# A change to a kernel

A Trainium2 kernel in Tile. Each change is traced through the code before it is run; then its result is given, and at the end why.

## The inputs

From the reference program:

~~~python
D_MODEL = 2048
BATCH = 1
SEQ = 512
DEPTH = 1
CHUNK = 64
Q_BLOCK = 2 * CHUNK
POOL_WIDTH = D_MODEL // 2
POOL_WINDOWS = (2, 4, 8, 16)
POOL_GROUPS = len(POOL_WINDOWS)
POOL_GROUP_WIDTH = POOL_WIDTH // POOL_GROUPS
SB_WIDTH = D_MODEL - POOL_WIDTH
SB_HEAD_DIM = 128
SB_HEADS = SB_WIDTH // SB_HEAD_DIM
MIX_WIDTH = POOL_WIDTH + SB_WIDTH
IN_PROJ_WIDTH = POOL_WIDTH + 3 * SB_WIDTH
D_FF = 4 * D_MODEL
DEEPNORM_ALPHA = (2.0 * DEPTH) ** 0.25
DEEPNORM_BETA = (8.0 * DEPTH) ** -0.25
LN_EPS = 1e-5
kernel_name = "hybrid_pool_stickbreaking_deepnorm_block"
_drawn_inputs = setup_inputs
def setup_inputs(seed: int = 0) -> dict:
    key = jax.random.key(seed)
    ks = jax.random.split(key, 16)
    f32 = jnp.float32
    x = jax.random.normal(ks[0], (BATCH, SEQ, D_MODEL), f32)
    ln_in_g = 1.0 + 0.02 * jax.random.normal(ks[1], (D_MODEL,), f32)
    ln_in_b = 0.02 * jax.random.normal(ks[2], (D_MODEL,), f32)
    w_in = jax.random.normal(ks[3], (DEPTH, D_MODEL, IN_PROJ_WIDTH), f32) * D_MODEL ** -0.5
    w_pool = jax.random.normal(ks[4], (DEPTH, POOL_GROUPS, POOL_GROUP_WIDTH, POOL_GROUP_WIDTH), f32) * POOL_GROUP_WIDTH ** -0.5
    pool_scale = 1.0 + 0.02 * jax.random.normal(ks[5], (DEPTH, POOL_GROUPS, POOL_GROUP_WIDTH), f32)
    w_out = jax.random.normal(ks[6], (DEPTH, MIX_WIDTH, D_MODEL), f32) * (MIX_WIDTH ** -0.5 * DEEPNORM_BETA)
    ln1_g = 1.0 + 0.02 * jax.random.normal(ks[7], (DEPTH, D_MODEL), f32)
    ln1_b = 0.02 * jax.random.normal(ks[8], (DEPTH, D_MODEL), f32)
    w_ff1 = jax.random.normal(ks[9], (DEPTH, D_MODEL, D_FF), f32) * D_MODEL ** -0.5
    b_ff1 = 0.02 * jax.random.normal(ks[10], (DEPTH, D_FF), f32)
    w_ff2 = jax.random.normal(ks[11], (DEPTH, D_FF, D_MODEL), f32) * (D_FF ** -0.5 * DEEPNORM_BETA)
    b_ff2 = 0.02 * jax.random.normal(ks[12], (DEPTH, D_MODEL), f32)
    ln2_g = 1.0 + 0.02 * jax.random.normal(ks[13], (DEPTH, D_MODEL), f32)
    ln2_b = 0.02 * jax.random.normal(ks[14], (DEPTH, D_MODEL), f32)
    return {"x": x, "ln_in_g": ln_in_g, "ln_in_b": ln_in_b, "w_in": w_in,
            "w_pool": w_pool, "pool_scale": pool_scale, "w_out": w_out,
            "ln1_g": ln1_g, "ln1_b": ln1_b, "w_ff1": w_ff1, "b_ff1": b_ff1,
            "w_ff2": w_ff2, "b_ff2": b_ff2, "ln2_g": ln2_g, "ln2_b": ln2_b}
def setup_inputs(seed=0):
    import zlib
    import numpy as np
    out = dict(_drawn_inputs(seed))
    spreads = {}
    factors = {'pool_scale': 8.0,
     'ln1_g': 2.709,
     'ln1_b': 2.765,
     'b_ff1': 4.694,
     'b_ff2': 18.186,
     'ln2_g': 7.614,
     'ln2_b': 7.713,
     'ln_in_b': 6.111}
    for name, (base, spread) in spreads.items():
        noise = np.random.default_rng([zlib.crc32(name.encode()), seed]).standard_normal(out[name].shape)
        drawn = base * np.exp(spread * noise) if base else spread * noise
        out[name] = __import__('jax').numpy.asarray(drawn.astype(out[name].dtype))
    for name, factor in factors.items():
        out[name] = (out[name] * factor).astype(out[name].dtype)
    return out
~~~

## The kernel

This version passes the check below.

~~~python
import math
from contextlib import ExitStack
import concourse.bass as bass
import concourse.tile as tile
from concourse import mybir
from concourse.masks import make_identity
from concourse._compat import with_exitstack
F32 = mybir.dt.float32
F32R = mybir.dt.float32r
AF = mybir.ActivationFunctionType
ALU = mybir.AluOpType
P = 128
N = 512
WINDOWS = (2, 4, 8, 16)
PAD = 16
EPS = 1e-5
ALPHA = 2.0 ** 0.25
@with_exitstack
def block_kernel(
    ctx: ExitStack,
    tc: tile.TileContext,
    vecs: bass.AP,
    x: bass.AP,
    ln_in_g: bass.AP,
    ln_in_b: bass.AP,
    w_in: bass.AP,
    w_pool: bass.AP,
    w_out: bass.AP,
    ln1_g: bass.AP,
    ln1_b: bass.AP,
    w_ff1: bass.AP,
    w_ff2: bass.AP,
    b_ff2: bass.AP,
    ln2_g: bass.AP,
    ln2_b: bass.AP,
    out: bass.AP,
):
    nc = tc.nc
    D = x.shape[2]
    S = x.shape[1]
    DFF = w_ff1.shape[2]
    KC = D // P
    NT = S // P
    NQ = D // N
    HEADS = 8
    PW = D // 2
    QK_SCALE = 1.0 / math.sqrt(P)
    x2 = x[0]
    out2 = out[0]
    w_in2, w_out2 = w_in[0], w_out[0]
    w1, w2 = w_ff1[0], w_ff2[0]
    const = ctx.enter_context(tc.tile_pool(name="const", bufs=1))
    slots = ctx.enter_context(tc.tile_pool(name="slots", bufs=1))
    wp = ctx.enter_context(tc.tile_pool(name="wp", bufs=2))
    tmp = ctx.enter_context(tc.tile_pool(name="tmp", bufs=2))
    small = ctx.enter_context(tc.tile_pool(name="small", bufs=2))
    ps_mm = ctx.enter_context(tc.tile_pool(name="ps_mm", bufs=5, space=bass.MemoryType.PSUM))
    ps_aux = ctx.enter_context(tc.tile_pool(name="ps_aux", bufs=3, space=bass.MemoryType.PSUM))
    def slot(i, name, dt=F32R):
        return slots.tile([P, N], dt, tag=f"s{i}", name=name)
    def mm_bank(name):
        return ps_mm.tile([P, N], F32, tag="mm", name=name)
    def aux_bank(name):
        return ps_aux.tile([P, N], F32, tag="aux", name=name)
    def f(ap):
        return ap.bitcast(F32)
    def after(ins, earlier):
        tc.add_manual_dep(ins.ins, earlier.ins.name, mybir.DependencyInfo(
            mybir.DependencyClass.Sync, mybir.DependencyReason.DATA), reason="whole bank")
    def big(i, name):
        return slots.tile([P, 4, N], F32R, tag=f"b{i}", name=name)
    def rows_tile(i, name, dt=F32):
        return slots.tile([P, NQ, N], dt, tag=f"y{i}", name=name)
    xt = [None] * NT
    def load_x(tb, cut=1):
        xt[tb] = rows_tile(tb, f"x_{tb}")
        rows = x2[tb * P:(tb + 1) * P, :].rearrange("p (q n) -> p q n", n=N)
        for q in range(0, NQ, NQ // cut):
            nc.sync.dma_start(xt[tb][:, q:q + NQ // cut, :], rows[:, q:q + NQ // cut, :])
    load_x(0, NQ)
    vecT = const.tile([P, vecs.shape[1]], F32, name="vecT")
    nc.scalar.dma_start(vecT, vecs)
    nc.scalar.preload_act_table(AF.Sqrt)
    load_x(1)
    ident = const.tile([P, P], F32, name="ident")
    make_identity(nc, ident)
    strict_f = tmp.tile([P, PAD + N], F32, tag="full", name="strict_f")[:, :P]
    nc.gpsimd.memset(strict_f, 1.0)
    nc.gpsimd.affine_select(out=strict_f, in_=strict_f, compare_op=ALU.is_gt, fill=0.0,
                            base=0, pattern=[[-1, P]], channel_multiplier=1)
    strict = const.tile([P, P], F32R, name="strict")
    nc.vector.tensor_copy(strict, strict_f)
    ones_f = tmp.tile([P, PAD + N], F32, tag="full", name="ones_f")[:, :P]
    nc.vector.memset(ones_f, 1.0)
    ones = const.tile([P, P], F32R, name="ones")
    nc.vector.tensor_copy(ones, ones_f)
    cmask = const.tile([P, 2 * P], F32, name="cmask")
    nc.gpsimd.memset(cmask, 1.0)
    nc.gpsimd.affine_select(out=cmask, in_=cmask, compare_op=ALU.is_gt, fill=0.0,
                            base=-P, pattern=[[1, 2 * P]], channel_multiplier=-1)
    inv_cnt = const.tile([P, PAD], F32, name="inv_cnt")
    for t in range(PAD):
        nc.gpsimd.memset(inv_cnt[:, t:t + 1], 1.0 / (t + 1))
    eps_t = const.tile([P, 1], F32, name="eps_t")
    nc.vector.memset(eps_t, EPS)
    g_in = vecT[:, 0:KC]
    b_in = vecT[:, KC:2 * KC]
    g_1 = vecT[:, 2 * KC:3 * KC]
    b_1 = vecT[:, 3 * KC:4 * KC]
    p_sc = vecT[:, 4 * KC:4 * KC + 8]
    NF = DFF // P
    b_f1 = vecT[:, 4 * KC + 8:4 * KC + 8 + NF]
    def row_stats(t, name, keep, earlier=None):
        st = small.tile([P, NQ, 6], F32, name=f"st_{name}", tag="st")
        for q in range(NQ):
            bn = nc.vector.bn_stats(st[:, q, :], t[:, q, :])
            if earlier:
                after(bn, earlier)
        return finish_stats(st, name, keep)
    def finish_stats(st, name, keep):
        mv = keep.tile([P, 2], F32, name=f"mv_{name}", tag=f"mv_{name}")
        nc.vector.bn_aggr(mv, st.rearrange("p a b -> p (a b)"))
        v = small.tile([P, 1], F32, name=f"v_{name}", tag="v")
        nc.vector.tensor_scalar_add(v, mv[:, 1:2], EPS)
        sd = small.tile([P, 1], F32, name=f"sd_{name}", tag="sd")
        nc.scalar.activation(sd, mv[:, 1:2], AF.Sqrt, bias=eps_t)
        r = small.tile([P, 1], F32, name=f"r_{name}", tag="r")
        nc.vector.reciprocal(r, sd)
        a = small.tile([P, 1], F32, name=f"a_{name}", tag="a")
        nc.vector.tensor_scalar(a, r, v, r, op0=ALU.mult, op1=ALU.mult)
        nc.vector.tensor_scalar(a, a, -0.5, 1.5, op0=ALU.mult, op1=ALU.add)
        rs = keep.tile([P, 1], F32, name=f"rs_{name}", tag=f"rs_{name}")
        nc.vector.tensor_tensor(rs, r, a, op=ALU.mult)
        return mv[:, 0:1], rs
    GK = 2
    def parts_of(raw, name):
        wh, wl = [], []
        for i in range(GK):
            h = wp.tile([P, N], F32R, tag="wh", bufs=4, name=f"wh_{name}_{i}")
            l = wp.tile([P, N], F32R, tag="wl", bufs=4, name=f"wl_{name}_{i}")
            nc.scalar.copy(h, raw[:, i, :])
            nc.vector.tensor_tensor(l, raw[:, i, :], f(h), op=ALU.subtract)
            wh.append(h)
            wl.append(l)
        return wh, wl
    def weights(src, name):
        raw = wp.tile([P, GK, N], F32, tag="raw", bufs=3, name=f"raw_{name}")
        with tc.high_priority(offset=600):
            nc.sync.dma_start(raw, src)
            return parts_of(raw, name)
    def product(src_of, kcs, xh, xl, names, stationary_w, beside=None):
        banks = [mm_bank(n) for n in names]
        for g in range(0, len(kcs), GK):
            wh, wl = weights(src_of(g), f"{names[0]}_{g}")
            for i in range(GK):
                kc = kcs[g + i]
                first, last = g + i == 0, g + i == len(kcs) - 1
                for j, bank in enumerate(banks):
                    js = slice(j * P, (j + 1) * P)
                    if stationary_w:
                        ops = ((wh[i][:, js], xh[kc]), (wh[i][:, js], xl[kc]), (wl[i][:, js], xh[kc]))
                    else:
                        ops = ((xh[kc][:, js], wh[i]), (xh[kc][:, js], wl[i]), (xl[kc][:, js], wh[i]))
                    for n, (a, b) in enumerate(ops):
                        mm = nc.tensor.matmul(bank, a, b, start=first and n == 0, stop=last and n == 2)
            if beside:
                beside(g // GK, mm)
        return banks
    def cols(w, c0, order=None):
        def src_of(g):
            k0 = (order[g] if order else g) * P
            return w[k0:k0 + GK * P, c0:c0 + N].rearrange("(c p) n -> p c n", p=P)
        return src_of
    def split_from(bank, hi, lo, scale=1.0):
        nc.scalar.activation(hi, bank, AF.Copy, scale=scale)
        nc.vector.scalar_tensor_tensor(lo, bank, scale, f(hi), op0=ALU.mult, op1=ALU.subtract)
    all_kc = list(range(KC))
    def resident(src_of, kcs, dst, name, hi_copy=None, lo_eng=None, between=(), spare=False):
        for g in range(0, len(kcs), GK):
            if spare and 6 <= g < 14:
                raw = [wp.tile([P, N], F32, tag=t, bufs=4, name=f"raw_{name}_{g}_{t}") for t in ("wh", "wl")]
                for i in range(GK):
                    nc.sync.dma_start(raw[i], src_of(g)[:, i, :])
            else:
                raw = wp.tile([P, GK, N], F32, tag="raw", bufs=3, name=f"raw_{name}_{g}")
                nc.sync.dma_start(raw, src_of(g))
                if spare:
                    raw = [raw[:, i, :] for i in range(GK)]
            if g in between:
                load_x(between[g])
            for i, (h, l, r) in enumerate(dst(g, raw)):
                (hi_copy(g + i) if hi_copy else nc.scalar.copy)(h, r)
                (lo_eng or nc.vector).tensor_tensor(l, r, f(h), op=ALU.subtract)
    def each(base, his, los, name):
        def dst(g, raw):
            for i in range(GK):
                his[g + i] = slot(base + 2 * (g + i), f"{name}h{g + i}")
                los[g + i] = slot(base + 2 * (g + i) + 1, f"{name}l{g + i}")
                yield his[g + i], los[g + i], raw[i] if isinstance(raw, list) else raw[:, i, :]
        return dst
    vh, vl = [None] * 2, [None] * 2
    def v_tiles(half):
        vh[half] = rows_tile(2 * half, f"vh{half}", F32R)
        vl[half] = rows_tile(2 * half + 1, f"vl{half}", F32R)
    def v_out(half, tb, bank):
        split_from(bank, vh[half][:, tb, :], vl[half][:, tb, :])
    def v_block(half):
        banks = product(cols(w_in2, PW + 2 * PW + half * N), all_kc, hTh, hTl,
                        [f"v{half}_{tb}" for tb in range(NT)], False)
        v_tiles(half)
        for tb, bank in enumerate(banks):
            v_out(half, tb, bank)
    def rows_first(bank, tb, xh, xl, wh, wl, kcs, earlier=None):
        ts_ = slice(tb * P, (tb + 1) * P)
        last = len(kcs) - 1
        for n, kc in enumerate(kcs):
            nc.tensor.matmul(bank, xh[kc][:, ts_], wh[n], start=n == 0, stop=False)
            nc.tensor.matmul(bank, xl[kc][:, ts_], wh[n], start=False, stop=False)
        for n, kc in enumerate(kcs):
            mm = nc.tensor.matmul(bank, xh[kc][:, ts_], wl[n], start=False, stop=n == last)
            if earlier and n == 6:
                after(mm, earlier)
    def three(bank, a, b, first, last):
        (ah, al), (bh, bl) = a, b
        for n, (l, r) in enumerate(((ah, bh), (ah, bl), (al, bh))):
            mm = nc.tensor.matmul(bank, l, r, start=first and n == 0, stop=last and n == 2)
        return mm
    hTh_t = [big(g, f"hTh{g}") for g in range(4)]
    hTl_t = [big(4 + g, f"hTl{g}") for g in range(4)]
    hTh = [hTh_t[kc // 4][:, kc % 4, :] for kc in range(KC)]
    hTl = [hTl_t[kc // 4][:, kc % 4, :] for kc in range(KC)]
    stats0 = []
    wvh, wvl = [None] * KC, [None] * KC
    v0_banks = []
    done = []
    turned = [[] for _ in range(NT)]
    def norm_in(tb):
        mu, rs = row_stats(xt[tb], f"in{tb}", const, done[min(2 * tb - 1, NQ - 1)] if tb else None)
        done.clear()
        stats0.append((mu, rs))
        ts_ = slice(tb * P, (tb + 1) * P)
        for q in range(NQ):
            xq = xt[tb][:, q, :]
            nc.vector.tensor_scalar(xq, xq, mu, rs, op0=ALU.subtract, op1=ALU.mult)
            pt = aux_bank(f"pt{tb}_{q}").rearrange("p (c t) -> p c t", t=P)
            full = (tmp.tile([P, N], F32, tag="w", bufs=3, name=f"full{tb}_{q}") if q % 2 else
                    tmp.tile([P, PAD + N], F32, tag="full", name=f"full{tb}_{q}")[:, :N]).rearrange(
                "p (c t) -> p c t", t=P)
            for c in range(4):
                kc = 4 * q + c
                tr = nc.tensor.transpose(pt[:, c, :], xq[:, c * P:(c + 1) * P], ident)
            turned[tb].append(tr)
            for c in range(4):
                kc = 4 * q + c
                after(nc.scalar.activation(full[:, c, :], pt[:, c, :], AF.Identity,
                                           scale=g_in[:, kc:kc + 1], bias=b_in[:, kc:kc + 1]), tr)
            nc.vector.tensor_copy(hTh_t[q][:, :, ts_], full)
            done.append(nc.vector.tensor_tensor(hTl_t[q][:, :, ts_], full, f(hTh_t[q][:, :, ts_]), op=ALU.subtract))
    norm_in(0)
    resident(cols(w_in2, 3 * PW), all_kc, each(32, wvh, wvl, "wv"), "wv",
             lambda c: nc.vector.tensor_copy if c == 0 or c % 2 else nc.scalar.copy,
             nc.gpsimd,
             {8: 2, 14: 3}, True)
    norm_in(1)
    for tb in range(NT):
        if 2 <= tb + 1 < NT:
            norm_in(tb + 1)
        bank = mm_bank(f"v0_{tb}")
        rows_first(bank, tb, hTh, hTl, wvh, wvl, all_kc,
                   turned[tb + 1][2] if 2 <= tb + 1 < NT else None)
        v0_banks.append(bank)
    v_tiles(0)
    for tb, bank in enumerate(v0_banks):
        v_out(0, tb, bank)
    mixh, mixl = [None] * KC, [None] * KC
    def qk_src(pair):
        def src_of(g):
            k0 = g * P
            return [w_in2[k0:k0 + GK * P, PW + o + pair * 256:PW + o + pair * 256 + 256].rearrange(
                "(c p) n -> p c n", p=P) for o in (0, PW)]
        return src_of
    def qk_block(pair):
        names = [f"qk{pair}_{j}" for j in range(4)]
        banks = [mm_bank(n) for n in names]
        for g in range(0, KC, GK):
            raw = wp.tile([P, GK, N], F32, tag="raw", bufs=3, name=f"raw_qk{pair}_{g}")
            with tc.high_priority(offset=600):
                for o, s in enumerate(qk_src(pair)(g)):
                    nc.sync.dma_start(raw[:, :, o * 256:(o + 1) * 256], s)
                wh, wl = parts_of(raw, f"qk{pair}_{g}")
            for i in range(GK):
                kc = g + i
                for j, bank in enumerate(banks):
                    js = slice(j * P, (j + 1) * P)
                    ops = ((wh[i][:, js], hTh[kc]), (wh[i][:, js], hTl[kc]), (wl[i][:, js], hTh[kc]))
                    for n, (a, b) in enumerate(ops):
                        nc.tensor.matmul(bank, a, b, start=kc == 0 and n == 0, stop=kc == KC - 1 and n == 2)
        parts = []
        for j, bank in enumerate(banks):
            h = slot(48 + 2 * j, f"qkh{pair}_{j}")
            l = slot(48 + 2 * j + 1, f"qkl{pair}_{j}")
            split_from(bank, h, l, QK_SCALE if j < 2 else 1.0)
            parts.append((h, l))
        return parts
    GROUPS = (((0, 0, 512, 0),), ((1, 128, 384, 0),), ((2, 256, 256, 0), (3, 256, 256, 256)))
    where = {kb: (gi, t0, n, o) for gi, group in enumerate(GROUPS) for kb, t0, n, o in group}
    def sums_after(head, sph, spl, ls):
        l1, l2 = ls[1], ls[2]
        nc.vector.tensor_tensor(l2[:, :256], l2[:, :256], l2[:, 256:], op=ALU.add)
        nc.vector.tensor_tensor(l1[:, P:], l1[:, P:], l2[:, :256], op=ALU.add)
        if head == 7:
            t2, t1l = slot(49, f"t2_{head}"), slot(48, f"t1l{head}")[:, :384]
        else:
            t2 = tmp.tile([P, PAD + N], F32R, tag="full", name=f"t2_{head}")
            t1l = tmp.tile([P, PAD + N], F32R, tag="u", bufs=2, name=f"t1l{head}")[:, :384]
        t2h, t2l = t2[:, :256], t2[:, 256:512]
        t1h = slot(62, f"t1h{head}")[:, :384]
        for h, lo, t in ((t2h, t2l, l2[:, :256]), (t1h, t1l, l1)):
            nc.scalar.copy(h, t)
            nc.vector.tensor_tensor(lo, t, f(h), op=ALU.subtract)
        later = {0: (t1h, t1l, 384), 1: (t2h, t2l, 256), 2: (sph[2][:, 256:], spl[2][:, 256:], 256)}
        sums = []
        for gi, group in enumerate(GROUPS):
            e = aux_bank(f"e{head}_{gi}")
            for kb, t0, n, o in reversed(group):
                nc.tensor.matmul(e[:, o:o + n], strict, sph[gi][:, o:o + n], start=True, stop=False)
                nc.tensor.matmul(e[:, o:o + n], strict, spl[gi][:, o:o + n], start=False, stop=kb == 3)
                if kb < 3:
                    th, tl, n2 = later[kb]
                    nc.tensor.matmul(e[:, o + n - n2:o + n], ones, th, start=False, stop=False)
                    nc.tensor.matmul(e[:, o + n - n2:o + n], ones, tl, start=False, stop=True)
            sums.append(e)
        return sums
    def l_tile(gi, name, head):
        if gi == 2 and head == 7:
            return slot(52, name, F32)
        if gi < 2:
            return slot(62 + gi, name, F32)
        return tmp.tile([P, PAD + N], F32, tag="full", name=name)[:, :N]
    def attention(head, qp, kp):
        half, hh = head // 4, head % 4
        sph, spl, ws, zs, ls = [], [], [], [], []
        for gi, group in enumerate(GROUPS):
            width = group[-1][2] + group[-1][3]
            z = aux_bank(f"z{head}_{gi}")
            for kb, t0, n, o in group:
                ks = slice(kb * P, (kb + 1) * P)
                mm = three(z[:, o:o + n], (kp[0][:, ks], kp[1][:, ks]),
                           (qp[0][:, t0:t0 + n], qp[1][:, t0:t0 + n]), True, True)
            zs.append(z[:, :width])
        for gi, zz in enumerate(zs):
            l = l_tile(gi, f"l{head}_{gi}", head)[:, :zz.shape[1]]
            after(nc.scalar.activation(l, zz, AF.Abs), mm)
            ls.append(l)
        for l in ls:
            ex = nc.scalar.activation(l, l, AF.Exp, scale=-1.0)
        for l in ls:
            after(nc.scalar.activation(l, l, AF.Ln, bias=1.0), ex)
        for gi, group in enumerate(GROUPS):
            zz, l = zs[gi], ls[gi]
            width = zz.shape[1]
            w = tmp.tile([P, N], F32, tag="w", bufs=3, name=f"w{head}_{gi}")[:, :width]
            nc.vector.scalar_tensor_tensor(w, zz, 0.0, l, op0=ALU.min, op1=ALU.subtract)
            nc.vector.scalar_tensor_tensor(l, zz, 0.0, l, op0=ALU.max, op1=ALU.add)
            for kb, t0, n, o in group:
                d = kb * P - t0 + P
                m = slice(o, o + d)
                nc.vector.tensor_tensor(l[:, m], l[:, m], cmask[:, 2 * P - d:], op=ALU.mult)
            h = slot(56 + 2 * gi, f"sph{head}_{gi}")[:, :width]
            lo = slot(57 + 2 * gi, f"spl{head}_{gi}")[:, :width]
            nc.scalar.copy(h, l)
            nc.vector.tensor_tensor(lo, l, f(h), op=ALU.subtract)
            sph.append(h)
            spl.append(lo)
            ws.append(w)
        sums = sums_after(head, sph, spl, ls)
        ah, al = [], []
        for gi, group in enumerate(GROUPS):
            width = group[-1][2] + group[-1][3]
            w = ws[gi]
            nc.vector.tensor_tensor(w, w, sums[gi][:, :width], op=ALU.subtract)
            nc.scalar.activation(w, w, AF.Exp)
            for kb, t0, n, o in group:
                d = kb * P - t0 + P
                m = slice(o, o + d)
                nc.vector.tensor_tensor(w[:, m], w[:, m], cmask[:, 2 * P - d:], op=ALU.mult)
            h = slot(56 + 2 * gi, f"ah{head}_{gi}")[:, :width]
            lo = slot(57 + 2 * gi, f"al{head}_{gi}")[:, :width]
            nc.scalar.copy(h, w)
            nc.vector.tensor_tensor(lo, w, f(h), op=ALU.subtract)
            ah.append(h)
            al.append(lo)
        o_ps = aux_bank(f"o{head}")
        for kb in range(NT):
            gi, t0, n, o = where[kb]
            hs = slice(hh * P, (hh + 1) * P)
            three(o_ps[:, t0:t0 + n], (vh[half][:, kb, hs], vl[half][:, kb, hs]),
                  (ah[gi][:, o:o + n], al[gi][:, o:o + n]), kb == 0, kb == NT - 1)
        c = 8 + head
        mixh[c] = slot(32 + 2 * head, f"mixh{c}")
        mixl[c] = slot(33 + 2 * head, f"mixl{c}")
        split_from(o_ps, mixh[c], mixl[c])
    def pool_block(half):
        banks = product(cols(w_in2, half * N), all_kc, hTh, hTl,
                        [f"p{half}_{j}" for j in range(4)], True)
        yh, yl = [], []
        for j, bank in enumerate(banks):
            win = WINDOWS[half * 2 + j // 2]
            u = tmp.tile([P, PAD + N], F32, tag="u", bufs=2, name=f"u{half}_{j}")
            nc.vector.memset(u[:, :PAD], 0.0)
            nc.scalar.copy(u[:, PAD:], bank)
            s, k, lo0 = u, 1, 0
            while k < win:
                nxt = tmp.tile([P, PAD + N], F32, tag="full", name=f"s{half}_{j}_{k}")
                lo1 = lo0 + k
                nc.vector.tensor_tensor(nxt[:, lo1:], s[:, lo1:], s[:, lo1 - k:PAD + N - k], op=ALU.add)
                s, k, lo0 = nxt, 2 * k, lo1
            y = u[:, PAD:]
            nc.vector.scalar_tensor_tensor(y[:, win:], s[:, PAD + win:], 1.0 / win, y[:, win:],
                                           op0=ALU.mult, op1=ALU.subtract)
            nc.vector.tensor_tensor(s[:, PAD:PAD + win], s[:, PAD:PAD + win], inv_cnt[:, :win], op=ALU.mult)
            nc.vector.tensor_tensor(y[:, :win], s[:, PAD:PAD + win], y[:, :win], op=ALU.subtract)
            if j == 0:
                yh_t = rows_tile(0, f"yh{half}", F32R)
                yl_t = rows_tile(1, f"yl{half}", F32R)
            h, l = yh_t[:, j, :], yl_t[:, j, :]
            nc.scalar.copy(h, y)
            nc.vector.tensor_tensor(l, y, f(h), op=ALU.subtract)
            yh.append(h)
            yl.append(l)
        for gg in range(2):
            g = half * 2 + gg
            raw = tmp.tile([P, 2, 256], F32, tag="w", bufs=3, name=f"rawp{g}")
            nc.sync.dma_start(raw, w_pool[0, g].rearrange("(c p) n -> p c n", p=P))
            if gg == 0:
                wph = slots.tile([P, 4, N], F32R, tag="y2", name=f"wph{half}")
                wpl = slots.tile([P, 4, N], F32R, tag="y3", name=f"wpl{half}")
            wh = wph[:, gg, :].rearrange("p (c n) -> p c n", c=2)
            wl = wpl[:, gg, :].rearrange("p (c n) -> p c n", c=2)
            nc.scalar.copy(wh, raw)
            nc.vector.tensor_tensor(wl, raw, f(wh), op=ALU.subtract)
            for m in range(2):
                pp = aux_bank(f"pp{g}_{m}")
                ms = slice(m * P, (m + 1) * P)
                for cc in range(2):
                    three(pp, (wh[:, cc, ms], wl[:, cc, ms]), (yh[gg * 2 + cc], yl[gg * 2 + cc]),
                          cc == 0, cc == 1)
                c = g * 2 + m
                mixh[c] = slot(48 + 2 * c, f"mixh{c}")
                mixl[c] = slot(49 + 2 * c, f"mixl{c}")
                sc = p_sc[:, c:c + 1]
                nc.scalar.activation(mixh[c], pp, AF.Copy, scale=sc)
                nc.vector.scalar_tensor_tensor(mixl[c], pp, sc, f(mixh[c]), op0=ALU.mult, op1=ALU.subtract)
    for half in range(2):
        if half:
            v_block(half)
        for pair in (2 * half, 2 * half + 1):
            parts = qk_block(pair)
            for i in range(2):
                attention(2 * pair + i, parts[i], parts[2 + i])
    pool_block(0)
    pool_block(1)
    acc_t = [rows_tile(tb, f"acc{tb}") for tb in range(NT)]
    acc = [[acc_t[tb][:, q, :] for q in range(NQ)] for tb in range(NT)]
    st1 = [small.tile([P, NQ, 6], F32, name=f"st1_{tb}", tag=f"st1_{tb}", bufs=1) for tb in range(NT)]
    order = list(range(8, 16)) + list(range(8))
    def residual(tb, q, bank):
        a = acc[tb][q]
        nc.vector.scalar_tensor_tensor(a, a, ALPHA, bank, op0=ALU.mult, op1=ALU.add)
        nc.vector.bn_stats(st1[tb][:, q, :], a)
    gin = {}
    def normed(q, tb, step, mm):
        if not (tb or step):
            gin[q] = [tmp.tile([P, N], F32, tag="w", bufs=3, name=f"{n}in{q}") for n in "gb"]
            nc.sync.dma_start(gin[q][0], ln_in_g[q * N:(q + 1) * N].partition_broadcast(P))
            nc.sync.dma_start(gin[q][1], ln_in_b[q * N:(q + 1) * N].partition_broadcast(P))
        a = acc[tb][q]
        mu, rs = stats0[tb]
        if not step:
            nc.sync.dma_start(a, x2[tb * P:(tb + 1) * P, q * N:(q + 1) * N])
            after(nc.vector.scalar_tensor_tensor(a, a, mu, gin[q][0], op0=ALU.subtract, op1=ALU.mult), mm)
        else:
            after(nc.vector.scalar_tensor_tensor(a, a, rs, gin[q][1], op0=ALU.mult, op1=ALU.add), mm)
    def beside_first(i, mm):
        if i >= 4:
            for step in range(2):
                normed(0, i - 4, step, mm)
    for q in range(NQ - 1):
        banks = product(cols(w_out2, q * N, order), order, mixh, mixl, [f"o{q}_{tb}" for tb in range(NT)], False,
                        beside_first if q == 0 else
                        lambda i, mm: normed(q, i // 2, i % 2, mm))
        for tb, bank in enumerate(banks):
            residual(tb, q, bank)
    woh_t, wol_t = [None] * 4, [None] * 4
    def wo_dst(g, raw):
        if g % 4 == 0:
            woh_t[g // 4] = big(g // 4, f"woh{g // 4}")
            wol_t[g // 4] = big(4 + g // 4, f"wol{g // 4}")
        c = g % 4
        yield woh_t[g // 4][:, c:c + GK, :], wol_t[g // 4][:, c:c + GK, :], raw
    resident(cols(w_out2, (NQ - 1) * N, order), all_kc, wo_dst, "wo")
    w1h, w1l = [None] * KC, [None] * KC
    h1h_t, h1l_t = [None] * 4, [None] * 4
    def half_out(tbs, beside=None):
        banks = [mm_bank(f"o3_{tb}") for tb in tbs]
        for n, kc in enumerate(order):
            for tb, bank in zip(tbs, banks):
                ts_ = slice(tb * P, (tb + 1) * P)
                mm = three(bank, (mixh[kc][:, ts_], mixl[kc][:, ts_]),
                           (woh_t[n // 4][:, n % 4, :], wol_t[n // 4][:, n % 4, :]), n == 0, n == KC - 1)
            if beside and n % 2:
                beside(n // 2, mm)
        for tb, bank in zip(tbs, banks):
            residual(tb, NQ - 1, bank)
    def half_norm(tbs):
        st = [finish_stats(st1[tb], f"n1{tb}", const) for tb in tbs]
        t0 = tbs[0] * P
        for q in range(NQ):
            for tb, (mu, rs) in zip(tbs, st):
                nc.vector.tensor_scalar(acc[tb][q], acc[tb][q], mu, rs, op0=ALU.subtract, op1=ALU.mult)
            if h1h_t[q] is None:
                h1h_t[q] = big(q, f"h1h{q}")
                h1l_t[q] = big(4 + q, f"h1l{q}")
            for c2 in range(0, 4, 2):
                pt = aux_bank(f"pu{t0}_{q}_{c2}").rearrange("p (c t) -> p c t", t=2 * P)
                full = tmp.tile([P, PAD + N], F32, tag="full", name=f"fu{t0}_{q}_{c2}")[:, :N].rearrange(
                    "p (c t) -> p c t", t=2 * P)
                for c in range(2):
                    kc = 4 * q + c2 + c
                    for i, tb in enumerate(tbs):
                        tr = nc.tensor.transpose(pt[:, c, i * P:(i + 1) * P],
                                                 acc[tb][q][:, (c2 + c) * P:(c2 + c + 1) * P], ident)
                for c in range(2):
                    kc = 4 * q + c2 + c
                    after(nc.scalar.activation(full[:, c, :], pt[:, c, :], AF.Identity,
                                               scale=g_1[:, kc:kc + 1], bias=b_1[:, kc:kc + 1]), tr)
                h = h1h_t[q][:, c2:c2 + 2, t0:t0 + 2 * P]
                nc.vector.tensor_copy(h, full)
                nc.vector.tensor_tensor(h1l_t[q][:, c2:c2 + 2, t0:t0 + 2 * P], full, f(h), op=ALU.subtract)
    half_out((0, 1), lambda i, mm: normed(NQ - 1, i // 2, i % 2, mm))
    half_norm((0, 1))
    half_out((2, 3))
    resident(cols(w1, 0), all_kc, each(32, w1h, w1l, "w1"), "w1")
    half_norm((2, 3))
    h1h = [h1h_t[kc // 4][:, kc % 4, :] for kc in range(KC)]
    h1l = [h1l_t[kc // 4][:, kc % 4, :] for kc in range(KC)]
    banks0 = [mm_bank(f"f0_0_{j}") for j in range(4)]
    for t0 in (0, 2 * P):
        ts_ = slice(t0, t0 + 2 * P)
        for kc in range(KC):
            for j, bank in enumerate(banks0):
                js = slice(j * P, (j + 1) * P)
                three(bank[:, ts_], (w1h[kc][:, js], w1l[kc][:, js]), (h1h[kc][:, ts_], h1l[kc][:, ts_]),
                      kc == 0, kc == KC - 1)
    for q in range(NQ):
        gb = tmp.tile([P, N], F32, tag="w", bufs=3, name=f"g1_{q}")
        bb = tmp.tile([P, N], F32, tag="w", bufs=3, name=f"b1_{q}")
        b2 = tmp.tile([P, N], F32, tag="w", bufs=3, name=f"b2_{q}")
        for t, vec in ((gb, ln1_g[0]), (bb, ln1_b[0]), (b2, b_ff2[0])):
            nc.sync.dma_start(t, vec[q * N:(q + 1) * N].partition_broadcast(P))
        nc.vector.scalar_tensor_tensor(b2, bb, ALPHA, b2, op0=ALU.mult, op1=ALU.add)
        for tb in range(NT):
            a = acc[tb][q]
            nc.vector.scalar_tensor_tensor(a, a, ALPHA, gb, op0=ALU.mult, op1=ALU.mult)
            nc.vector.tensor_tensor(a, a, b2, op=ALU.add)
    FS = 8
    NS = NF // FS
    def ff1(s):
        fh, fl = [], []
        base = 32 + (s % 2) * 16
        for blk in range(FS // 4):
            c0 = (s * FS + blk * 4) * P
            if s == 0 and blk == 0:
                banks = banks0
            else:
                banks = product(cols(w1, c0), all_kc, h1h, h1l,
                                [f"f{s}_{blk}_{j}" for j in range(4)], True)
            for j, bank in enumerate(banks):
                i = blk * 4 + j
                ch = s * FS + i
                r = tmp.tile([P, PAD + N], F32, tag="full", name=f"r{s}_{i}")[:, :N]
                nc.scalar.activation(r, bank, AF.Relu, bias=b_f1[:, ch:ch + 1])
                h = slot(base + 2 * i, f"fh{s}_{i}")
                l = slot(base + 2 * i + 1, f"fl{s}_{i}")
                nc.scalar.activation(h, r, AF.Square)
                nc.vector.tensor_tensor(r, r, r, op=ALU.mult)
                nc.vector.tensor_tensor(l, r, f(h), op=ALU.subtract)
                fh.append(h)
                fl.append(l)
        return fh, fl
    def w2_cols(s, q):
        def src_of(g):
            k0 = (s * FS + g) * P
            return w2[k0:k0 + GK * P, q * N:(q + 1) * N].rearrange("(c p) n -> p c n", p=P)
        return src_of
    def ff2(s, fh, fl, qs):
        for q in qs:
            banks = product(w2_cols(s, q), list(range(FS)), fh, fl, [f"g{s}_{q}_{tb}" for tb in range(NT)], False)
            for tb, bank in enumerate(banks):
                nc.vector.tensor_tensor(acc[tb][q], acc[tb][q], bank, op=ALU.add)
    prev = ff1(0)
    for s in range(NS - 1):
        nxt = ff1(s + 1)
        ff2(s, *prev, range(NQ))
        prev = nxt
    s = NS - 1
    fh, fl = prev
    ff2(s, fh, fl, (0, 1))
    w2h, w2l = {}, {}
    def w2_dst(q):
        def dst(g, raw):
            k = (q, g // 4)
            if g % 4 == 0:
                n = (q - 2) * 2 + g // 4
                w2h[k] = big(n, f"w2h{q}_{g}")
                w2l[k] = big(4 + n, f"w2l{q}_{g}")
            c = g % 4
            yield w2h[k][:, c:c + GK, :], w2l[k][:, c:c + GK, :], raw
        return dst
    def bcast(vec, q, name, base):
        t = slot(base, name, F32)
        nc.sync.dma_start(t, vec[q * N:(q + 1) * N].partition_broadcast(P))
        return t
    for q in (2, 3):
        resident(w2_cols(s, q), list(range(FS)), w2_dst(q), f"w2_{q}")
    g2 = [bcast(ln2_g[0], q, f"g2_{q}", 32 + q) for q in range(NQ)]
    b2 = [bcast(ln2_b[0], q, f"bb2_{q}", 36 + q) for q in range(NQ)]
    for tb in range(NT):
        st = small.tile([P, NQ, 6], F32, name=f"st2_{tb}", tag="st")
        for q in range(2):
            nc.vector.bn_stats(st[:, q, :], acc[tb][q])
        for q in (2, 3):
            bank = mm_bank(f"g{s}_{q}_{tb}")
            rows_first(bank, tb, fh, fl, [w2h[q, k // 4][:, k % 4, :] for k in range(FS)],
                       [w2l[q, k // 4][:, k % 4, :] for k in range(FS)], list(range(FS)))
            nc.vector.tensor_tensor(acc[tb][q], acc[tb][q], bank, op=ALU.add)
            nc.vector.bn_stats(st[:, q, :], acc[tb][q])
        mu, rs = finish_stats(st, f"n2{tb}", const)
        for q in range(NQ):
            a = acc[tb][q]
            nc.vector.scalar_tensor_tensor(a, a, mu, g2[q], op0=ALU.subtract, op1=ALU.mult)
            nc.vector.scalar_tensor_tensor(a, a, rs, b2[q], op0=ALU.mult, op1=ALU.add)
            nc.sync.dma_start(out2[tb * P:(tb + 1) * P, q * N:(q + 1) * N], a)
_INS = ['x', 'ln_in_g', 'ln_in_b', 'w_in', 'w_pool', 'w_out', 'ln1_g', 'ln1_b',
        'w_ff1', 'w_ff2', 'b_ff2', 'ln2_g', 'ln2_b']
_VECS = ['ln_in_g', 'ln_in_b', 'ln1_g', 'ln1_b', 'pool_scale', 'b_ff1']
_OUTS = [((1, 512, 2048), 'float32')]
def kernel(**inputs):
    import numpy as _np
    import concourse.bacc as _bacc
    import concourse.tile as _tile
    from concourse import mybir as _mybir
    from concourse.bass_utils import run_bass_kernel_spmd as _run
    nc = _bacc.Bacc("TRN2", target_bir_lowering=False, num_devices=1)
    arrays, args = {}, []
    given = {name: _np.asarray(inputs[name]) for name in _INS}
    vecs = _np.concatenate([_np.asarray(inputs[name]).reshape(-1, P) for name in _VECS]).T
    for name, a in [('vecs', vecs), *given.items()]:
        a = _np.ascontiguousarray(a)
        arrays[f"in_{name}_dram"] = a
        args.append(nc.dram_tensor(f"in_{name}_dram", a.shape, _mybir.dt.from_np(a.dtype), kind="ExternalInput").ap())
    for i, (shape, dtype) in enumerate(_OUTS):
        dt = _mybir.dt.from_np(_np.dtype(dtype))
        args.append(nc.dram_tensor(f"out_{i}_dram", shape, dt, kind="ExternalOutput").ap())
    with _tile.TileContext(nc, schedule_with_timeline_sim=True) as tc:
        block_kernel(tc, *args)
    r = _run(nc, [arrays], core_ids=[0])
    got = tuple(r.results[0][f"out_{i}_dram"] for i in range(len(_OUTS)))
    return got[0]
~~~

## The check

Each version is built for the chip and then run in the instruction-level simulator with its race detector on. The run must end, and the outputs must be finite and agree with the reference within bounds. A version can fail by a data race, a semaphore race, a deadlock, NaN or inf, wrong values, a read of memory that it has not written, or a refusal by the build. The simulator fills memory that was never written with NaN and refuses most reads of bytes that still belong to an earlier tile. Tile gives a tile its slot at its first write; tiles of one tag take their slots in the order in which the code first writes them, while other ready work may be reordered; a deadlock over slots is found when the kernel is built.

## Change 1, to the kernel above

~~~diff
--- before.py
+++ after.py
@@ -49,13 +49,21 @@
     out2 = out[0]
     w_in2, w_out2 = w_in[0], w_out[0]
     w1, w2 = w_ff1[0], w_ff2[0]
-    const = ctx.enter_context(tc.tile_pool(name="const", bufs=1))
-    slots = ctx.enter_context(tc.tile_pool(name="slots", bufs=1))
-    wp = ctx.enter_context(tc.tile_pool(name="wp", bufs=2))
-    tmp = ctx.enter_context(tc.tile_pool(name="tmp", bufs=2))
-    small = ctx.enter_context(tc.tile_pool(name="small", bufs=2))
-    ps_mm = ctx.enter_context(tc.tile_pool(name="ps_mm", bufs=5, space=bass.MemoryType.PSUM))
-    ps_aux = ctx.enter_context(tc.tile_pool(name="ps_aux", bufs=3, space=bass.MemoryType.PSUM))
+    def pool(stack, name, bufs, **kw):
+        return stack.enter_context(tc.tile_pool(name=name, bufs=bufs, reuse_waits="tile", **kw))
+    PSUM = bass.MemoryType.PSUM
+    const = pool(ctx, "const", 1)
+    small = pool(ctx, "small", 2)
+    rows = pool(ctx, "rows", 1)
+    scratch = ctx.enter_context(tc.tile_pool(name="scratch", bufs=1, space=bass.MemoryType.DRAM))
+    early = ctx.enter_context(ExitStack())
+    wide = pool(early, "wide", 1)
+    wp = pool(early, "wp", 2)
+    tmp = pool(early, "tmp", 2)
+    ps_mm = pool(early, "ps_mm", 5, space=PSUM)
+    ps_aux = pool(early, "ps_aux", 3, space=PSUM)
+    mixing = early.enter_context(ExitStack())
+    slots = pool(mixing, "slots", 1)
     def slot(i, name, dt=F32R):
         return slots.tile([P, N], dt, tag=f"s{i}", name=name)
     def mm_bank(name):
@@ -68,9 +76,9 @@
         tc.add_manual_dep(ins.ins, earlier.ins.name, mybir.DependencyInfo(
             mybir.DependencyClass.Sync, mybir.DependencyReason.DATA), reason="whole bank")
     def big(i, name):
-        return slots.tile([P, 4, N], F32R, tag=f"b{i}", name=name)
+        return wide.tile([P, 4, N], F32R, tag=f"b{i}", name=name)
     def rows_tile(i, name, dt=F32):
-        return slots.tile([P, NQ, N], dt, tag=f"y{i}", name=name)
+        return rows.tile([P, NQ, N], dt, tag=f"y{i}", name=name)
     xt = [None] * NT
     def load_x(tb, cut=1):
         xt[tb] = rows_tile(tb, f"x_{tb}")
@@ -220,10 +228,10 @@
             mm = nc.tensor.matmul(bank, xh[kc][:, ts_], wl[n], start=False, stop=n == last)
             if earlier and n == 6:
                 after(mm, earlier)
-    def three(bank, a, b, first, last):
+    def three(bank, a, b, first, last, free=False):
         (ah, al), (bh, bl) = a, b
         for n, (l, r) in enumerate(((ah, bh), (ah, bl), (al, bh))):
-            mm = nc.tensor.matmul(bank, l, r, start=first and n == 0, stop=last and n == 2)
+            mm = nc.tensor.matmul(bank, l, r, start=first and n == 0, stop=last and n == 2, skip_group_check=free)
         return mm
     hTh_t = [big(g, f"hTh{g}") for g in range(4)]
     hTl_t = [big(4 + g, f"hTl{g}") for g in range(4)]
@@ -433,8 +441,8 @@
             raw = tmp.tile([P, 2, 256], F32, tag="w", bufs=3, name=f"rawp{g}")
             nc.sync.dma_start(raw, w_pool[0, g].rearrange("(c p) n -> p c n", p=P))
             if gg == 0:
-                wph = slots.tile([P, 4, N], F32R, tag="y2", name=f"wph{half}")
-                wpl = slots.tile([P, 4, N], F32R, tag="y3", name=f"wpl{half}")
+                wph = rows.tile([P, 4, N], F32R, tag="y2", name=f"wph{half}")
+                wpl = rows.tile([P, 4, N], F32R, tag="y3", name=f"wpl{half}")
             wh = wph[:, gg, :].rearrange("p (c n) -> p c n", c=2)
             wl = wpl[:, gg, :].rearrange("p (c n) -> p c n", c=2)
             nc.scalar.copy(wh, raw)
@@ -563,77 +571,142 @@
             a = acc[tb][q]
             nc.vector.scalar_tensor_tensor(a, a, ALPHA, gb, op0=ALU.mult, op1=ALU.mult)
             nc.vector.tensor_tensor(a, a, b2, op=ALU.add)
-    FS = 8
-    NS = NF // FS
-    def ff1(s):
-        fh, fl = [], []
-        base = 32 + (s % 2) * 16
-        for blk in range(FS // 4):
-            c0 = (s * FS + blk * 4) * P
-            if s == 0 and blk == 0:
-                banks = banks0
-            else:
-                banks = product(cols(w1, c0), all_kc, h1h, h1l,
-                                [f"f{s}_{blk}_{j}" for j in range(4)], True)
-            for j, bank in enumerate(banks):
-                i = blk * 4 + j
-                ch = s * FS + i
-                r = tmp.tile([P, PAD + N], F32, tag="full", name=f"r{s}_{i}")[:, :N]
-                nc.scalar.activation(r, bank, AF.Relu, bias=b_f1[:, ch:ch + 1])
-                h = slot(base + 2 * i, f"fh{s}_{i}")
-                l = slot(base + 2 * i + 1, f"fl{s}_{i}")
-                nc.scalar.activation(h, r, AF.Square)
-                nc.vector.tensor_tensor(r, r, r, op=ALU.mult)
-                nc.vector.tensor_tensor(l, r, f(h), op=ALU.subtract)
-                fh.append(h)
-                fl.append(l)
-        return fh, fl
-    def w2_cols(s, q):
-        def src_of(g):
-            k0 = (s * FS + g) * P
-            return w2[k0:k0 + GK * P, q * N:(q + 1) * N].rearrange("(c p) n -> p c n", p=P)
-        return src_of
-    def ff2(s, fh, fl, qs):
-        for q in qs:
-            banks = product(w2_cols(s, q), list(range(FS)), fh, fl, [f"g{s}_{q}_{tb}" for tb in range(NT)], False)
-            for tb, bank in enumerate(banks):
-                nc.vector.tensor_tensor(acc[tb][q], acc[tb][q], bank, op=ALU.add)
-    prev = ff1(0)
-    for s in range(NS - 1):
-        nxt = ff1(s + 1)
-        ff2(s, *prev, range(NQ))
-        prev = nxt
-    s = NS - 1
-    fh, fl = prev
-    ff2(s, fh, fl, (0, 1))
-    w2h, w2l = {}, {}
-    def w2_dst(q):
-        def dst(g, raw):
-            k = (q, g // 4)
-            if g % 4 == 0:
-                n = (q - 2) * 2 + g // 4
-                w2h[k] = big(n, f"w2h{q}_{g}")
-                w2l[k] = big(4 + n, f"w2l{q}_{g}")
-            c = g % 4
-            yield w2h[k][:, c:c + GK, :], w2l[k][:, c:c + GK, :], raw
-        return dst
-    def bcast(vec, q, name, base):
-        t = slot(base, name, F32)
-        nc.sync.dma_start(t, vec[q * N:(q + 1) * N].partition_broadcast(P))
-        return t
-    for q in (2, 3):
-        resident(w2_cols(s, q), list(range(FS)), w2_dst(q), f"w2_{q}")
-    g2 = [bcast(ln2_g[0], q, f"g2_{q}", 32 + q) for q in range(NQ)]
-    b2 = [bcast(ln2_b[0], q, f"bb2_{q}", 36 + q) for q in range(NQ)]
-    for tb in range(NT):
+    mixing.close()
+    staging = early.enter_context(ExitStack())
+    stage = pool(staging, "stage", 1)
+    H2 = 2 * P
+    BLOCKS = NF // 4
+    PER = 4
+    NS = BLOCKS // PER
+    OPS = 7
+    fh_d = [scratch.tile([OPS, P, PER, N], F32R, name=f"fh_d{s}") for s in range(NS)]
+    fl_d = [scratch.tile([OPS, P, PER, N], F32R, name=f"fl_d{s}") for s in range(NS)]
+    def operands(b, banks):
+        g = stage.tile([P, OPS + 1, 2, H2], F32, tag="g", name=f"g{b}")
+        for j, bank in enumerate(banks):
+            r = tmp.tile([P, PAD + N], F32, tag="full", name=f"r{b}_{j}")[:, :N]
+            nc.scalar.activation(r, bank, AF.Relu, bias=b_f1[:, 4 * b + j:4 * b + j + 1])
+            r = r.rearrange("p (h t) -> p h t", h=2)
+            at = g[:, 0:8:7, j, :] if j < 2 else g[:, 1:3, j - 2, :]
+            nc.vector.tensor_tensor(at, r, r, op=ALU.mult)
+        a11, a12, a22, s1, s2, s3, s4, a21 = (g[:, o] for o in range(OPS + 1))
+        for o, x, y, op in ((s1, a21, a22, ALU.add), (s2, s1, a11, ALU.subtract),
+                            (s3, a11, a21, ALU.subtract), (s4, a12, s2, ALU.subtract)):
+            nc.vector.tensor_tensor(o, x, y, op=op)
+        full = g[:, :OPS].rearrange("p o i t -> p o (i t)")
+        h = stage.tile([P, OPS, N], F32R, tag="h", name=f"fh{b}")
+        l = stage.tile([P, OPS, N], F32R, tag="l", name=f"fl{b}")
+        nc.scalar.copy(h, full)
+        nc.vector.tensor_tensor(l, full, f(h), op=ALU.subtract)
+        for d, t in ((fh_d, h), (fl_d, l)):
+            nc.sync.dma_start(d[b // PER][:, :, b % PER, :].rearrange("o p n -> p o n"), t)
+    for b in range(BLOCKS):
+        operands(b, banks0 if b == 0 else product(cols(w1, b * N), all_kc, h1h, h1l,
+                                                  [f"f{b}_{j}" for j in range(4)], True))
+    staging.close()
+    early.close()
+    late = ctx.enter_context(ExitStack())
+    left = pool(late, "left", 1)
+    right = pool(late, "right", 1)
+    ps = pool(late, "ps", 4, space=PSUM)
+    def load_ops(s):
+        opnd = []
+        for o in range(OPS):
+            both = []
+            for d, n in ((fh_d, "h"), (fl_d, "l")):
+                t = left.tile([P, PER, 2, H2], F32R, tag=f"o{o}{n}", name=f"o{o}{n}{s}")
+                nc.sync.dma_start(t, d[s][o].rearrange("p u (i t) -> p u i t", i=2))
+                both.append(t)
+            opnd.append(both)
+        return opnd
+    def w2_unit(b, half, q, name):
+        k0 = b * N + half * H2
+        raw = right.tile([P, 2, N], F32, tag="raw", bufs=5, name=name)
+        nc.sync.dma_start(raw, w2[k0:k0 + H2, q * N:(q + 1) * N].rearrange("(c p) n -> p c n", p=P))
+        return raw
+    def parts(t, name):
+        h = right.tile([P, 2, N], F32R, tag="th", bufs=3, name=f"th_{name}")
+        l = right.tile([P, 2, N], F32R, tag="tl", bufs=3, name=f"tl_{name}")
+        nc.scalar.copy(h, t)
+        nc.vector.tensor_tensor(l, t, f(h), op=ALU.subtract)
+        return h, l
+    def times(banks, op, u, w, first, last):
+        (ah, al), (wh, wl) = op, w
+        for i in range(2):
+            for t, bank in enumerate(banks):
+                ts_ = slice(t * P, (t + 1) * P)
+                three(bank, (ah[:, u, i, ts_], al[:, u, i, ts_]), (wh[:, i, :], wl[:, i, :]),
+                      first and i == 0, last and i == 1, True)
+    def accumulate(banks, tb0, q):
+        for t, bank in enumerate(banks):
+            nc.vector.tensor_tensor(acc[tb0 + t][q], acc[tb0 + t][q], bank, op=ALU.add)
+    def pair(name, tag):
+        return [ps.tile([P, N], F32, tag=tag, name=f"{name}_{t}") for t in range(2)]
+    def columns(s, n, opnd, end=False):
+        A11, A12, A22, S1, S2, S3, S4 = opnd
+        x, v, w = (pair(f"{a}{s}_{n}", b) for a, b in (("x", "x"), ("v", "v"), ("w", "v")))
+        ahead = lambda: tc.high_priority(offset=400)
+        chain = []
+        for u in range(PER):
+            b, e = s * PER + u, (u == 0, u == PER - 1)
+            with ahead():
+                b11 = w2_unit(b, 0, n, f"b11_{s}_{n}_{u}")
+                b12 = w2_unit(b, 0, n + 2, f"b12_{s}_{n}_{u}")
+                p1 = parts(b11, f"1_{s}_{n}_{u}")
+                c = right.tile([P, 2, N], F32, tag=f"c{u}", name=f"c_{s}_{n}_{u}")
+                nc.vector.tensor_tensor(c, b12, b11, op=ALU.subtract)
+                p5 = parts(c, f"5_{s}_{n}_{u}")
+            chain.append(c)
+            times(x, A11, u, p1, *e)
+            times(v, S1, u, p5, *e)
+        accumulate(x, 0, n)
+        accumulate(v, 2, n + 2)
+        for u in range(PER):
+            b, e = s * PER + u, (False, u == PER - 1)
+            with ahead():
+                b22 = w2_unit(b, 1, n + 2, f"b22_{s}_{n}_{u}")
+                c = chain[u]
+                nc.vector.tensor_tensor(c, b22, c, op=ALU.subtract)
+                p6 = parts(c, f"6_{s}_{n}_{u}")
+                p3 = parts(b22, f"3_{s}_{n}_{u}")
+            times(x, S2, u, p6, *e)
+            times(v, S4, u, p3, *e)
+        accumulate(x, 0, n + 2)
+        accumulate(v, 0, n + 2)
+        for u in range(PER):
+            b, e = s * PER + u, (False, u == PER - 1)
+            with ahead():
+                b22 = w2_unit(b, 1, n + 2, f"b22b_{s}_{n}_{u}")
+                b12 = w2_unit(b, 0, n + 2, f"b12b_{s}_{n}_{u}")
+                nc.vector.tensor_tensor(b22, b22, b12, op=ALU.subtract)
+                p7 = parts(b22, f"7_{s}_{n}_{u}")
+            times(x, S3, u, p7, *e)
+        accumulate(x, 2, n + 2)
+        p4s = []
+        for u in range(PER):
+            b = s * PER + u
+            with ahead():
+                b21 = w2_unit(b, 1, n, f"b21_{s}_{n}_{u}")
+                p2 = parts(b21, f"2_{s}_{n}_{u}")
+                c = chain[u]
+                nc.vector.tensor_tensor(c, b21, c, op=ALU.subtract)
+                if not end:
+                    p4 = parts(c, f"4_{s}_{n}_{u}")
+            times(w, A12, u, p2, u == 0, u == PER - 1)
+            if not end:
+                times(x, A22, u, p4, False, u == PER - 1)
+        accumulate(w, 0, n)
+        if end:
+            between()
+            for u in range(PER):
+                with ahead():
+                    p4 = parts(chain[u], f"4_{s}_{n}_{u}")
+                times(x, A22, u, p4, False, u == PER - 1)
+        accumulate(x, 2, n)
+    g2, b2 = [], []
+    def norm_out(tb):
         st = small.tile([P, NQ, 6], F32, name=f"st2_{tb}", tag="st")
-        for q in range(2):
-            nc.vector.bn_stats(st[:, q, :], acc[tb][q])
-        for q in (2, 3):
-            bank = mm_bank(f"g{s}_{q}_{tb}")
-            rows_first(bank, tb, fh, fl, [w2h[q, k // 4][:, k % 4, :] for k in range(FS)],
-                       [w2l[q, k // 4][:, k % 4, :] for k in range(FS)], list(range(FS)))
-            nc.vector.tensor_tensor(acc[tb][q], acc[tb][q], bank, op=ALU.add)
+        for q in range(NQ):
             nc.vector.bn_stats(st[:, q, :], acc[tb][q])
         mu, rs = finish_stats(st, f"n2{tb}", const)
         for q in range(NQ):
@@ -641,6 +714,20 @@
             nc.vector.scalar_tensor_tensor(a, a, mu, g2[q], op0=ALU.subtract, op1=ALU.mult)
             nc.vector.scalar_tensor_tensor(a, a, rs, b2[q], op0=ALU.mult, op1=ALU.add)
             nc.sync.dma_start(out2[tb * P:(tb + 1) * P, q * N:(q + 1) * N], a)
+    def between():
+        for o, vec, to in ((0, ln2_g[0], g2), (4, ln2_b[0], b2)):
+            t = left.tile([P, NQ, N], F32, tag=f"o{o}h", name=f"ln2_{o}")
+            for q in range(NQ):
+                nc.sync.dma_start(t[:, q, :], vec[q * N:(q + 1) * N].partition_broadcast(P))
+                to.append(t[:, q, :])
+        for tb in range(2):
+            norm_out(tb)
+    for s in range(NS):
+        opnd = load_ops(s)
+        for n in range(2):
+            columns(s, n, opnd, s == NS - 1 and n == 1)
+    for tb in (2, 3):
+        norm_out(tb)
 _INS = ['x', 'ln_in_g', 'ln_in_b', 'w_in', 'w_pool', 'w_out', 'ln1_g', 'ln1_b',
         'w_ff1', 'w_ff2', 'b_ff2', 'ln2_g', 'ln2_b']
 _VECS = ['ln_in_g', 'ln_in_b', 'ln1_g', 'ln1_b', 'pool_scale', 'b_ff1']
~~~

### Trace

1. The diff in order.
- Pools: `pool(...)` adds `reuse_waits="tile"`. `rows` (y0..y3), `wide` (b0..b7), `slots` (inside `mixing`) and the DRAM pool `scratch` replace the single `slots`. `early` groups the pools that close before the late phase.
- `big` moves to `wide`. `rows_tile`, `wph` and `wpl` move to `rows`.
- `three` gains `free`, passed as `skip_group_check`.
- `mixing.close()`, then `stage` with tags g, h, l. DRAM tiles `fh_d`, `fl_d` are F32R `[7, P, 4, 512]`, four of each.
- `operands` writes seven Winograd left operands per block to DRAM.
- Late pools: `left` has 14 tags; `right` has raw, th, tl, c0..c3; `ps` has tags x and v, 4 banks each.
- `columns` forms seven products per column pair. `between` and `norm_out` finish.

2. Are the left operands correctly placed? For j=0, `at = g[:, 0:8:7, j, :]` names indices 0 and 7, so token half 0 goes to `a11` and half 1 to `a21`. For j=2, `g[:, 1:3, 0, :]` gives `a12` and `a22`. The names unpack as a11=0, a12=1, a22=2, s1..s4=3..6, a21=7. All eight are written before the sums read them: j=0,1 fill both chunks of 0 and 7, and j=2,3 fill both chunks of 1 and 2. `g[:, :OPS]` then carries A11, A12, A22, S1..S4, the order that `columns` unpacks.

3. Does the algebra hold? The code gives S1=a21+a22, S2=S1-a11, S3=a11-a21, S4=a12-S2. On the right, c=b12-b11 (T1), then c=b22-c (T2), then c=b21-c, which is -T4. Bank x holds P1, then P1+P6, then +P7, then -P4. Bank v holds P5, then P5+P3. C11 receives P1 and w=P2. C12 receives x=P1+P6 and v=P5+P3. C22 receives P5 and then P1+P6+P7. C21 receives P1+P6+P7-P4. These are the Winograd formulas. Row index `b * N + half * H2` matches feature halves j<2 and j>=2. The values are right.

4. Does continuing x after a read lose the sum? The first product starts with `start=True` at u=0, i=0, and later calls pass `first=False`. VectorE reads do not change the written bits, and the Trainium skill's PSUM page allows a synchronised read in mid-accumulation. No other start touches those banks before the next pair is allocated. Each bank is a whole `[P, N]` tile, and `skip_group_check` covers the stop that precedes further adds.

5. PSUM count: early 5+3=8 banks, closed before `ps`; late x 4 + v 4 = 8. It fits exactly. `w` shares tag v with `v`: two pairs fill four slots, and the next column's v waits only on the earlier v, already accumulated.

6. Can th/tl (3 slots) or raw (5) deadlock? At u=0, p1 and p5 take two; at u=1 p1 takes the third and p5 waits for the first p1's matmuls. Those need only p1 and A11, already written in code order. Raw b11 and b12 are released after the parts and c are formed. For the end column, `between` runs before the p4 parts; these need only chain tiles and free th slots. The `ln2_` tiles take tags o0h and o4h, whose readers A11 and S2 finished in earlier passes. No cycle appears.

7. Name check: `pair` and `parts` were loop names in the attention code; the new defs rebind them before `columns` runs. Inside `load_x`, `rows` is local, while `rows_tile` sees the pool. `between` is defined before the loop that calls `columns`. Nothing is unbound.

8. Are the new DMAs legal? The store is `nc.sync.dma_start(d[b // PER][:, :, b % PER, :]...` from h or l. Source t is F32R and destination `fh_d` is F32R. The load is `nc.sync.dma_start(t, d[s][o]...)` with t again F32R in `left`. In the Trainium skill, the page "DMA: Bandwidth & Descriptors" ties casting to the GpSimd queue and says that a float32r source is read as float32, so a float32r destination always casts. It states that this tie is enforced at build time. Here both sides are nominally the same type, yet the rule makes the copy float32 to float32r, hence a cast, on the SP queue.

9. Does any line avoid that? No bitcast to F32 appears on d, t or either slice; `f(...)` is not applied. Every other DMA destination in the kernel is F32: raw, vecT, x tiles, acc, `bcast` with dt F32, gin, gb, bb, b2, out. So these are the first float32r destinations, and the old code gives no support for them. The first offending instruction is in `operands(0, ...)`, reached on every build.

10. SBUF in the late phase, in bytes per partition. `left`: 14 x 8192 = 114688. `right`: raw 5 x 4096 = 20480, th 12288, tl 12288, c 16384, together 61440. `rows`: 4 x 8192 = 32768. Subtotal 208896.
`const`: vecT 136 x 4 = 544; ident, strict, ones 1536; cmask 1024; inv_cnt 64; eps 32 padded; 12 mv and 12 rs at 32 each, 768. Sum 3968. `small`: st 192, st1 384, v/sd/r/a 8 x 32 = 256. Sum 832.
Total 213696, against about 212,800: over by about 900 bytes with each small tile padded to 32 bytes. Unpadded, the small pools take 3316 + 608 = 3924, total 212820, which is about at that limit.

11. The same method for the early phase: slots 65536, wide 65536, rows 32768, wp 28672, tmp 14592, const and small 4800, total 211904. That is below about 212,800, consistent with the version that passes. With `stage` (g 16384, h 14336, l 14336 = 45056) replacing slots it is smaller. So the late total is a second likely refusal; the limit is given as approximate, and padding decides it.

12. DRAM ordering: `fh_d[s]` is a tile of a Tile pool, written by four blocks and read by `load_ops(s)`; Tile tracks tile accesses and supplies the semaphores. `scratch` has distinct names per s; each default-tag question is left open, and all eight have to live together. The printed lines name them separately. This is no race.

13. Weighing: arithmetic, PSUM and slot order hold. The float32r DMA destination on `nc.sync` is met first, at trace time, on every schedule. The late SBUF sum is a second build-time refusal, less sure. Both point to the same outcome: the build is forecast to refuse the kernel.

Verdict before the run: the build refuses it (chance of passing: 20 in 100).

### Result

The version was refused by the build.

~~~text
ValueError: only gpsimd can initiate dmas that cast (dtypes that differ, or float32r to float32r), but attempted to cast in_=AP(tensor=Tile(name='fh0_5867', shape=VecI64([128, 7, 512]), dtype=dt.float32r, base_partition=0, manual_sbuf_range=None, manual_base_name=None, donated_from=None), offset=0, ap=[[3584, 128], [512, 7], [1, 512]], const_val=None, runtime_checks=(), dep_tracking_offset=None) to out=AP(tensor=Tile(name='fh_d0_5842', shape=VecI64([7, 128, 4, 512]), dtype=dt.float32r, base_partition=0, manual_sbuf_range=None, manual_base_name=None, donated_from=None), offset=0, ap=[[2048, 128], [262144, 7], [1, 512]], const_val=None, runtime_checks=(), dep_tracking_offset=None)
  line 753, in kernel: block_kernel(tc, *args)
  line 604, in block_kernel: operands(b, banks0 if b == 0 else product(cols(w1, b * N), all_kc, h1h, h1l,
  line 602, in operands: nc.sync.dma_start(d[b // PER][:, :, b % PER, :].rearrange("o p n -> p o n"), t)
~~~

## Trying a fix

Steps 8 and 9 found it: `fh0` `[128, 7, 512]` and `fh_d0` are both float32r on `nc.sync`; the `fl` stores and `load_ops` share it. Stores need F32 on both sides, loads the GpSimd queue. Step 10's overrun of about 900 bytes, likely next, can be cured by one `raw` buffer fewer.

~~~diff
--- before.py
+++ after.py
@@ -580,6 +580,6 @@
     NS = BLOCKS // PER
     OPS = 7
-    fh_d = [scratch.tile([OPS, P, PER, N], F32R, name=f"fh_d{s}") for s in range(NS)]
-    fl_d = [scratch.tile([OPS, P, PER, N], F32R, name=f"fl_d{s}") for s in range(NS)]
+    fh_d = [scratch.tile([OPS, P, PER, N], F32, name=f"fh_d{s}") for s in range(NS)]
+    fl_d = [scratch.tile([OPS, P, PER, N], F32, name=f"fl_d{s}") for s in range(NS)]
     def operands(b, banks):
         g = stage.tile([P, OPS + 1, 2, H2], F32, tag="g", name=f"g{b}")
@@ -600,5 +600,5 @@
         nc.vector.tensor_tensor(l, full, f(h), op=ALU.subtract)
         for d, t in ((fh_d, h), (fl_d, l)):
-            nc.sync.dma_start(d[b // PER][:, :, b % PER, :].rearrange("o p n -> p o n"), t)
+            nc.sync.dma_start(d[b // PER][:, :, b % PER, :].rearrange("o p n -> p o n"), f(t))
     for b in range(BLOCKS):
         operands(b, banks0 if b == 0 else product(cols(w1, b * N), all_kc, h1h, h1l,
@@ -616,5 +616,5 @@
             for d, n in ((fh_d, "h"), (fl_d, "l")):
                 t = left.tile([P, PER, 2, H2], F32R, tag=f"o{o}{n}", name=f"o{o}{n}{s}")
-                nc.sync.dma_start(t, d[s][o].rearrange("p u (i t) -> p u i t", i=2))
+                nc.gpsimd.dma_start(t, d[s][o].rearrange("p u (i t) -> p u i t", i=2))
                 both.append(t)
             opnd.append(both)
@@ -622,5 +622,5 @@
     def w2_unit(b, half, q, name):
         k0 = b * N + half * H2
-        raw = right.tile([P, 2, N], F32, tag="raw", bufs=5, name=name)
+        raw = right.tile([P, 2, N], F32, tag="raw", bufs=4, name=name)
         nc.sync.dma_start(raw, w2[k0:k0 + H2, q * N:(q + 1) * N].rearrange("(c p) n -> p c n", p=P))
         return raw
~~~

The stores become plain F32 copies of already rounded bits, and the loads cast to float32r on the queue that may cast, which leaves those values unchanged. Four `raw` buffers bring the padded late total to 209600 bytes, below about 212,800. At most two raw tiles are needed together, so no slot cycle arises. The remaining risks are the DRAM tiles' tags, the GpSimd cast itself, and a fault in the late pools that the refusal hid. Chance of passing: 72 in 100.

The patched version passed the check.

The run confirms that the patch cures the refusal: the patched version builds and passes in the simulator. It was not run on a chip. It gives up one `raw` buffer of weight prefetch. No run tested that hunk alone, so whether five buffers fit stays open. "Stores need F32 on both sides, loads the GpSimd queue" is too strong: the message would allow the stores on GpSimd, and `f(t)` as a load's destination would be float32 on both sides.

## Why change 1 failed

The deciding rule is the builder's: a DMA into a float32r destination counts as a cast, even from float32r, and only GpSimd may issue one. The Trainium skill's page "DMA: Bandwidth & Descriptors" agrees. Before the change float32r tiles were written by the compute engines alone: DMAs landed in `F32` tiles such as `raw`, and engine instructions such as `nc.scalar.copy` and `nc.vector.tensor_tensor` made the parts from them, so no DMA met the rule.

On a chip. The build refuses this version, so no program exists and nothing reaches a chip.

The trace in hindsight. The forecast was right, by the right cause. Steps 8 and 9 decided it.

Step 9 lists "`bcast` with dt F32" among the other destinations. The change deletes `bcast`; the ln2 vectors go to `left.tile([P, NQ, N], F32, ...)`. The conclusion stands.

Step 10 recounts to 213696 padded and 212820 unpadded against about 212,800. That second refusal was never met: the refusal came first, and the patched version has one `raw` buffer fewer, which makes its padded late total 209600.

Step 12 left the default tags in `scratch` open. The patched version keeps those names and that pool and passes, which settles the doubt in the simulator. The same pass bears out steps 3 to 5 on algebra, accumulation and banks, and step 6 on slots, there with four `raw` buffers where the step counted five.

To carry over. When a change spills tiles through DRAM, check the dtype on both sides of each store and reload: a float32r destination counts as a cast even from float32r and is refused off the GpSimd queue. With both sides viewed as float32 the DMA is a plain copy, which the sync queue may issue too.
